# A change to a kernel

A Trainium2 kernel in raw Bass. Each change is traced through the code before it is run; then its result is given, and at the end why.

## The inputs

From the reference program:

~~~python
D_MODEL = 1024
BATCH = 1
SEQ = 512
DEPTH = 1
MIX_WIDTH = D_MODEL
ATTN_WIDTH = D_MODEL // 2
GDN_WIDTH = MIX_WIDTH - ATTN_WIDTH
DIFF_HEAD_DIM = 128
DIFF_QK_DIM = DIFF_HEAD_DIM // 2
DIFF_HEADS = ATTN_WIDTH // DIFF_HEAD_DIM
ATTN_BLOCK = 128
GDN_HEAD_DIM = 128
GDN_HEADS = GDN_WIDTH // GDN_HEAD_DIM
CONV_WIDTH = 4
GDN_CHUNK = 64
IN_COLS = 3 * ATTN_WIDTH + 4 * GDN_WIDTH + 2 * GDN_HEADS
N_KEYS = 128
N_EXPERTS = N_KEYS * N_KEYS
PEER_HEADS = 8
PEER_TOPK = 16
PEER_KEY_DIM = 256
PEER_HALF = PEER_KEY_DIM // 2
PEER_BLOCK = 128
MOD_CHUNKS = 6
NORM_EPS = 1e-6
NEG_INF = -1e30
kernel_name = "hymba_diffattn_gdn_peer_layer"
_drawn_inputs = setup_inputs
def setup_inputs(seed: int = 0) -> dict:
    key = jax.random.key(seed)
    ks = jax.random.split(key, 24)
    D = D_MODEL
    def nrm(k, shape, scale):
        return jax.random.normal(k, shape, jnp.float32) * scale
    dt = jnp.exp(jax.random.uniform(ks[10], (DEPTH, GDN_HEADS), jnp.float32,
                                    minval=math.log(1e-3), maxval=math.log(1e-1)))
    return {
        "x": nrm(ks[0], (BATCH, SEQ, D), 1.0),
        "c": nrm(ks[1], (BATCH, D), 1.0),
        "w_mod": nrm(ks[2], (DEPTH, D, MOD_CHUNKS * D), 0.5 * D ** -0.5),
        "b_mod": nrm(ks[3], (DEPTH, MOD_CHUNKS * D), 0.01),
        "pre_mix_gain": 1.0 + nrm(ks[4], (DEPTH, D), 0.02),
        "post_mix_gain": 1.0 + nrm(ks[5], (DEPTH, D), 0.02),
        "pre_ffn_gain": 1.0 + nrm(ks[6], (DEPTH, D), 0.02),
        "post_ffn_gain": 1.0 + nrm(ks[7], (DEPTH, D), 0.02),
        "w_in": nrm(ks[8], (DEPTH, D, IN_COLS), D ** -0.5),
        "conv_w": nrm(ks[9], (DEPTH, CONV_WIDTH, 3 * GDN_WIDTH), CONV_WIDTH ** -0.5),
        "a_log": jnp.log(jax.random.uniform(ks[11], (DEPTH, GDN_HEADS), jnp.float32,
                                             minval=1.0, maxval=16.0)),
        "dt_bias": dt + jnp.log(-jnp.expm1(-dt)),
        "lambda_q1": nrm(ks[12], (DEPTH, DIFF_QK_DIM), 0.1),
        "lambda_k1": nrm(ks[13], (DEPTH, DIFF_QK_DIM), 0.1),
        "lambda_q2": nrm(ks[14], (DEPTH, DIFF_QK_DIM), 0.1),
        "lambda_k2": nrm(ks[15], (DEPTH, DIFF_QK_DIM), 0.1),
        "attn_norm_gain": 1.0 + nrm(ks[16], (DEPTH, DIFF_HEAD_DIM), 0.02),
        "gdn_norm_gain": 1.0 + nrm(ks[17], (DEPTH, GDN_HEAD_DIM), 0.02),
        "w_out": nrm(ks[18], (DEPTH, MIX_WIDTH, D), MIX_WIDTH ** -0.5),
        "w_query": nrm(ks[19], (DEPTH, D, PEER_HEADS * PEER_KEY_DIM), D ** -0.5),
        "sub_keys": nrm(ks[20], (DEPTH, PEER_HEADS, 2, N_KEYS, PEER_HALF), PEER_HALF ** -0.5),
        "expert_down": nrm(ks[21], (DEPTH, N_EXPERTS, D), D ** -0.5),
        "expert_up": nrm(ks[22], (DEPTH, N_EXPERTS, D), D ** -0.5),
    }
def setup_inputs(seed=0):
    import zlib
    import numpy as np
    out = dict(_drawn_inputs(seed))
    spreads = {}
    factors = {'post_ffn_gain': 8.0, 'lambda_q2': 4.591, 'gdn_norm_gain': 3.018}
    for name, (base, spread) in spreads.items():
        noise = np.random.default_rng([zlib.crc32(name.encode()), seed]).standard_normal(out[name].shape)
        drawn = base * np.exp(spread * noise) if base else spread * noise
        out[name] = __import__('jax').numpy.asarray(drawn.astype(out[name].dtype))
    for name, factor in factors.items():
        out[name] = (out[name] * factor).astype(out[name].dtype)
    return out
~~~

## The kernel

This version passes the check below. Parts that the changes do not touch are left out, as marked.

~~~python
import math
from contextlib import ExitStack
import concourse.bass as bass
from concourse import mybir
F32 = mybir.dt.float32
F32R = mybir.dt.float32r
BF16 = mybir.dt.bfloat16
I32 = mybir.dt.int32
U32 = mybir.dt.uint32
ALU = mybir.AluOpType
ACT = mybir.ActivationFunctionType
AX_X = mybir.AxisListType.X
P = 128
D = 1024
SEQ = 512
KD = D // P
NB = SEQ // P
H = 4
HD = 128
QK = 64
CH = 128
NCH = SEQ // CH
CJ = 64
EPS = 1e-6
NEG = -1e30
LOG_FLOOR = -1e4
LOWEST = -3.4e38
LAMBDA_INIT = 0.8 - 0.6 * math.exp(0.0)
PH = 8
TOPK = 16
N_TILES = 128
T_VA, T_Z, T_KQ, T_GDN, T_OUT, T_QUERY = 0, 4, 8, 16, 28, 36
SLOT0 = T_KQ + 2
N_MOD = 48
T_DOWN = 52
T_UP = T_DOWN + N_TILES
T_ALL = T_UP + N_TILES
RAW = 4
SPLIT = 2
AHEAD = RAW + 2
WSLOT = 4
BEST = [9 + 24 * b for b in range(NB)]
NG = NB - 1
TD = NG * P
# ... lines 45 to 59 stand in the diff
WARM = 10
FINISH = (3, 0, 1, 2)
def mod_order(m):
    half, r = divmod(m, 24)
    return (3 * half + r % 2, r // 2) if r < 16 else (3 * half + 2, r - 16)
def build(nc, x, c, mod_tiles, mod_bias_col, gain_cols, in_tiles,
          ba_w, conv_col, a_log, dt_bias, lambdas, head_gain_cols, out_tiles, query_tiles, keys_t,
          expert_tiles, out):
    act_dram = nc.dram_tensor("act_scratch", (N_TILES, P, SEQ), F32).ap()
    gate_flat = nc.dram_tensor("gate_scratch", (CELLS + NG * P * PICKS,), F32).ap()
    gate_dram = gate_flat[0:CELLS].rearrange("(n p t) -> n p t", n=N_TILES, p=P)
    x1_dram = nc.dram_tensor("x1_scratch", (NB, P, D), F32).ap()
    with ExitStack() as ctx:
        def sem(name):
            return ctx.enter_context(nc.semaphore(name))
        cursor = [17408]
        def at(name, shape, dt, offset=None):
            size = 2 if dt == BF16 else 4
            for n in shape[1:]:
                size *= n
            offset = cursor[0] if offset is None else offset
            cursor[0] = offset + (size + 31) // 32 * 32
            assert cursor[0] <= 229344, (name, cursor[0])
            return nc.alloc_sbuf_tensor_at(name, shape, dt, offset=offset)
        ident = at("ident", [P, P], F32)
        acol = at("acol", [P, 2, KD], F32)
        bcol = at("bcol", [P, 2, KD], F32)
        gaincol = at("gaincol", [P, 4, KD], F32)
        modbcol = at("modbcol", [P, 6, KD], F32)
        small = at("small", [P, 64], F32)
        iota16 = at("iota16", [P, TOPK], BF16)
        iotaN = at("iotaN", [P, P], F32)
        gate_m_at = cursor[0]
        gate_m = at("gate_m", [P, D], F32)
        gate_f = at("gate_f", [P, D], F32)
        raw = at("raw", [P, RAW, D], F32)
        whi = at("whi", [P, SPLIT, D], F32R)
        wlo = at("wlo", [P, SPLIT, D], F32R)
        acts = cursor[0]
        act_hi = at("act_hi", [P, KD, SEQ], F32R)
        act_lo = at("act_lo", [P, KD, SEQ], F32R)
        phase = cursor[0]
# ... lines 102 to 107 left out
        cursor[0] -= 4 * D * 4
        onat = at("onat", [P, NB, D], F32, cursor[0] - 4 * D * 4)
        xs2 = at("xs2", [P, NB, D], F32, cursor[0] - 4 * D * 4)
        kq = cursor[0]
# ... lines 112 to 114 left out
        va_at = cursor[0]
        va = at("va", [P, NB, 512], F32)
        zs = at("zs", [P, NB, 512], F32)
        k_at = cursor[0] + 4 * SEQ * 4
        qkvT = at("qkvT", [P, 12, SEQ], F32)
        u = at("u", [P, NB, 512], F32, cursor[0] - 4 * SEQ * 4)
        t_base = cursor[0]
# ... lines 122 to 124 left out
        after_t = cursor[0]
# ... lines 126 to 136 left out
        ones = at("ones", [P, P], F32, cursor[0] - 512 * 4)
        mrow = at("mrow", [P, 576], F32, cursor[0] + 3 * P * 4)
# ... lines 139 to 154 left out
        egT = at("egT", [P, NB, 512], F32, cursor[0] - NB * 512 * 4)
# ... lines 156 to 168 left out
        def mask4(m):
            return masks[:, m, :].unsqueeze(1).to_broadcast([P, H, P])
# ... lines 171 to 176 left out
        eps_t = small[:, 0:1]
        ssq = small[:, 4:8]
        rstd = small[:, 8:12]
        ssq2 = small[:, 32:40]
        asm = small[:, 40:52].rearrange("p (s v) -> p s v", s=2)
        rx = small[:, 56:60]
        G_BETA, G_Y, G_AY, G_SP, G_LNB, G_A, G_DEC, G_BEXP, G_LOG = range(9)
        G_C, G_B = G_Y, G_AY
        QK_STEPS = (6, 7, 8, 9)
        VK_STEPS = (10, 12, 14, 16)
        V_STEPS = (6, 7, 8, 9)
        CONV_STEPS = {10: (2, 3, 4, 5), 11: (5, 6, 7, 8)}
        CROW_STEPS = (1, 4, 5)
        CEXP_STEPS = (2, 3, 5, 6)
        SUMS_AT = 10
        ROW_BANK = (3, 4, 5, 2)
        GRAM_BANK = (6, 0, 3, 4)
        T1_BANK = (5, 2, 3, 4)
        def g16(i):
            return gsm[:, 16 * i:16 * i + 16]
        g_last = gsm[:, 144:160]
        sums = gsm[:, 216:264]
        cum, cum_last, k_sums, q_sums = (gsm[:, 216 + 16 * i:232 + 16 * i] for i in range(4))
        o_ms = gsm[:, 176:208]
        def heads(g0):
            return o_ms.rearrange("p (b g) -> p b g", b=NB)[:, :, g0:g0 + 4]
        alog4 = gsm[:, 208:212]
        dt4 = gsm[:, 212:216]
        bank = [ctx.enter_context(nc.psum_tensor(f"bank{i}", [P, 512], F32)) for i in range(8)]
        cursor[0] = phase
        S = at("S", [P, NB, 2 * PH, P], F32)
        keys = at("keys", [P, 2 * PH, P], F32)
        qTs = at("qTs", [P, 2, SEQ], F32)
        hfl2 = at("hfl2", [P, 4, SEQ], F32)
        modf = at("modf", [P, 8, D], F32, phase + 32 * 1024)
        zeros = at("zeros", [P, NB * SEQ], F32, kq)
        cursor[0] = phase + 64 * 1024
        whi4 = at("whi4", [P, WSLOT, D], F32R)
        wlo4 = at("wlo4", [P, WSLOT, D], F32R)
        late = cursor[0]
# ... lines 217 to 224 stand in the diff
        posi = at("posi", [P, P], U32)
        posf = at("posf", [P, P], BF16)
        pick = at("pick", [P, 3, P], F32)
        gsum = at("gsum", [P, 2 * PH], F32)
        esp = at("esp", [P, P], F32)
        first_u = at("first_u", [P, P], U32)
        first_f = at("first_f", [P, P], F32)
        cell = at("cell", [P, P], F32)
# ... lines 233 to 238 stand in the diff
        coef = at("coef", [P, WSLOT, TD], F32)
        chi = at("chi", [P, WSLOT, TD], F32R)
        clo = at("clo", [P, WSLOT, TD], F32R)
        idx_row = at("idx_row", [P, P], U32)
        idx_act = at("idx_act", [P, P], U32)
        gsp = at("gsp", [P, P], F32)
        asp = at("asp", [P, P], F32)
        assert cursor[0] <= phase + 32 * 1024
        rows = at("rows", [P, ROWS, D], F32, phase + 32 * 1024)
        ysq = at("ysq", [P, NB, D], F32, phase + 32 * 1024)
        x1 = at("x1", [P, NB, D], F32, late)
        yo = at("yo", [P, NB, D], F32)
        ysp = at("ysp", [P, D], F32)
        csp = at("csp", [P, P], F32)
        tokcol = small[:, 60:64]
        s_raw = [sem(f"raw_landed{i}") for i in range(RAW)]
        s_hi = sem("split_hi_ready")
        s_lo = sem("split_lo_ready")
        s_used = sem("split_used")
        s_x = [sem(f"x_landed{b}") for b in range(NB)]
        s_crow = sem("c_landed")
        s_c = sem("consts_landed")
        s_hc = sem("head_consts_landed")
        s_modl = [sem(f"mod_then_act_landed{i}") for i in range(4)]
        s_modl += [sem(f"mod_then_gates_landed{i}") for i in range(4)]
        s_modu = sem("mod_used")
        s_pool = sem("pool_consts")
        s_xij = sem("masks_made")
        s_cc = sem("c_silu")
        s_cols = sem("mod_columns_read")
        s_ssq = sem("sum_of_squares")
        s_msq = sem("mean_square")
        s_rt = sem("root")
        s_rst = sem("inverse_root")
        s_xs = sem("x_scaled")
        s_xsd = sem("x_squared_then_scaled_by_vector")
        s_xcp = sem("x_transposed_copied")
        s_xs1 = sem("x1_scaled")
        s_xT = sem("x_transposed")
        s_hf = sem("h_float")
# ... lines 279 to 348 left out
        s_x1o = sem("x1_stored")
        s_key = sem("keys_landed")
        s_qT = sem("query_copied")
        s_qs = sem("key_scores")
        s_S = sem("key_scores_copied")
        s_act = sem("gelu_done")
# ... lines 355 to 392 left out
        def _(sp):
# ... lines 394 to 406 left out
            def load_raw(n, src):
                if n >= RAW:
                    sp.wait_ge(s_lo, n - RAW + 1)
# ... lines 410 to 438 left out
            for b in range(NB):
                sp.wait_ge(s_x1[b], 1)
                dq(x1_dram[b], xn[:, b, :]).then_inc(s_x1o, 16)
            sp.wait_ge(s_hlo, 2 * KD)
            sp.wait_ge(s_x1o, 16 * NB)
# ... lines 444 to 446 left out
            for n in range(AHEAD):
                load_raw(T_DOWN + n, expert_tiles[n])
            def down_tiles(t0, count):
                with sp.Fori(0, count // 4) as i:
                    for j in range(4):
                        t = i * 4 + (t0 + j)
                        sp.wait_ge(s_act, t + 1)
                        dq(act_dram[t], aout[:, j % 2, :]).then_inc(s_ast[j % 2], 16)
                        sp.wait_ge(s_lo, t + (T_DOWN + AHEAD - RAW + 1))
                        slot = (T_DOWN + AHEAD + j) % RAW
# ... lines 457 to 465 left out
            for r in range(2):
                sp.wait_ge(s_sct[r], 8 * PICKS * NG)
# ... lines 468 to 474 left out
            def up_tile(t, j, raw_more, gates_more):
                slot = (T_UP + AHEAD + j) % RAW
                if raw_more:
                    sp.wait_ge(s_lo, t + (T_UP + AHEAD - RAW + 1))
# ... lines 479 to 503 left out
        def _(pool):
# ... lines 505 to 511 left out
                   allow_small_or_imprecise_dtypes=True)
            g.iota(iota16[:], pattern=[[1, TOPK]], base=0, channel_multiplier=0,
                   allow_small_or_imprecise_dtypes=True)
            g.iota(iotaN[:], pattern=[[1, P]], base=0, channel_multiplier=0,
                   allow_small_or_imprecise_dtypes=True)
            g.iota(tokcol, pattern=[[P, NB]], base=0, channel_multiplier=1,
                   allow_small_or_imprecise_dtypes=True)
            g.drain()
            g.affine_select(out=ident[:], in_=ident[:], compare_op=ALU.not_equal, fill=1.0, base=0,
                            pattern=[[-1, P]], channel_multiplier=1).then_inc(s_pool, 1)
            def lo(n, j):
                pool.wait_ge(s_hi, n + 1)
                g.tensor_tensor(wlo[:, j % SPLIT, :], raw[:, j % RAW, :],
                                whi[:, j % SPLIT, :].bitcast(F32), ALU.subtract).then_inc(s_lo, 1)
            def lows(t0, t1):
                with pool.Fori(0, (t1 - t0) // RAW) as i:
                    for j in range(RAW):
                        lo(i * RAW + (t0 + j), t0 + j)
            def by_head(ap):
                return ap.rearrange("p (h n) -> p h n", h=H)
            pool.wait_ge(s_lo, T_KQ)
            lows(T_KQ, T_OUT)
            pool.wait_ge(s_sc, H * NB)
            g.memset(zeros[:], 0.0).then_inc(s_zm, 1)
            pool.wait_ge(s_kg, 2 * NB)
            pool.wait_ge(s_ce, NB)
            for t in range(NB):
                q = qkvT[:, 0:H, t * P:(t + 1) * P]
                last = g.tensor_tensor(q, q, by_head(egT[:, t, :]), ALU.mult)
            last.then_inc(s_qg, 1)
            for n in range(T_OUT, T_OUT + 2):
                lo(n, n)
            pool.wait_ge(s_uw, NB)
            for c in range(NCH - 1):
                pool.wait_ge(s_st, c + 1)
                g.tensor_tensor(by_head(carried), by_head(state[:]),
                                g_last[:, 4 * c:4 * c + 4].unsqueeze(2).to_broadcast([P, H, P]),
                                ALU.mult).then_inc(s_car, 1)
            for n in range(T_OUT + 2, T_QUERY):
                pool.wait_ge(s_hi, n + 1)
                h, l = out_weights(n)
# ... lines 553 to 559 stand in the diff
            act_cells = act_dram.rearrange("n p s -> (n p s)").unsqueeze(1)
            expert_rows = expert_tiles.rearrange("n p d -> (n p) d")
            gate_cells = gate_flat.unsqueeze(1)
            pool.wait_ge(s_zst, 16 * TD * P // (NB * SEQ))
            for b in range(NG):
                for k in range(PICKS):
                    if k % MGROUP == 0:
                        pool.wait_ge(s_mrg, (b * PICKS + k) // MGROUP + 1)
# ... lines 568 to 575 stand in the diff
                        in_=merged[:, b, k:k + 1], in_offset=None).then_inc(s_sct[q % 2], 16)
            def gather_acts(q):
                if q >= 2:
                    pool.wait_ge(s_csp, q - 1)
                for k in range(q * APICK, (q + 1) * APICK):
                    g.indirect_dma_start(
                        out=asp[:, k:k + 1], out_offset=None, in_=act_cells,
                        in_offset=bass.IndirectOffsetOnAxis(ap=idx_act[:, k:k + 1], axis=0)
                    ).then_inc(s_asp[q % 2], 16)
            def gather_rows(q):
                for k in range(q * APICK, (q + 1) * APICK):
                    if k >= ROWS:
                        pool.wait_ge(s_axpy, k - ROWS + 1)
                    g.indirect_dma_start(
                        out=rows[:, k % ROWS, :], out_offset=None, in_=expert_rows,
                        in_offset=bass.IndirectOffsetOnAxis(ap=idx_row[:, k:k + 1], axis=0)
                    ).then_inc(s_rowl[k % ROWS // 2], 16)
            pool.wait_ge(s_idx, 1)
            gather_rows(0)
            for r in range(2):
                pool.wait_ge(s_ast[r], 16 * (N_TILES // 2))
            gather_acts(0)
            for q in range(1, PICKS // APICK):
                gather_acts(q)
                gather_rows(q)
        @block.scalar
        def _(act):
            sc = nc.scalar
            def hi(n):
                raw_wait(act, n)
                if n >= T_DOWN:
                    sc.copy(whi4[:, n % WSLOT, :], raw[:, n % RAW, :]).then_inc(s_hi, 1)
                    return
                if n >= SPLIT:
                    act.wait_ge(s_used, n - SPLIT + 1)
                sc.copy(whi[:, n % SPLIT, :], raw[:, n % RAW, :]).then_inc(s_hi, 1)
            act.wait_ge(s_crow, 16)
            sc.activation(gate_f[:], c_row[:], ACT.Silu).then_inc(s_cc, 1)
            act.wait_ge(s_pool, 1)
            sc.activation(rx[:, 0:1], eps_t, ACT.Sqrt)
            for b in range(2):
# ... lines 617 to 626 left out
            def x_copied(k):
                act.wait_ge(s_xT, k + 1)
                sc.copy(qkvT[:, k, :], bank[k][:]).then_inc(s_xcp, 1)
            def h_made(k):
# ... lines 631 to 640 left out
                sc.copy(act_hi[:, k, :], wk[:, k % 4, :]).then_inc(s_hhi, 1)
# ... lines 642 to 651 left out
            sc.copy(baw_hi[:], baw[:]).then_inc(s_bas, 1)
# ... lines 653 to 661 left out
            def shifted(half, buf):
                for k in range(KD + 1):
# ... lines 664 to 671 left out
                    if k >= 1:
# ... lines 673 to 676 left out
                        sc.copy(act_hi[:, k - 1, :], buf[:, (k - 1) % 4, :]).then_inc(s_hhi, 1)
            hi(T_KQ)
            act.wait_ge(s_used, T_KQ - 1)
            for b in range(NB):
                sc.copy(va[:, b, :], bank[b][:]).then_inc(s_nat, 1)
# ... lines 682 to 711 left out
            def copy_t(i):
# ... lines 713 to 716 left out
                sc.copy(pT[:, i % 2, 0:n], bank[6][:, 0:n]).then_inc(s_ptc, 1)
            for s in range(T_OUT - SLOT0):
# ... lines 719 to 722 left out
                if s == H * NB:
                    act.wait_ge(s_used, T_OUT - 1)
                    sc.copy(v_copy[10][:], bank[T_OUT % 2][:]).then_inc(s_vc, 1)
# ... lines 726 to 752 left out
            sc.copy(v_copy[11][:], bank[(T_OUT - 1) % 2][:]).then_inc(s_vc, 1)
            def first_t(t):
                act.wait_ge(s_t1, t + 1)
                sc.copy(Tm[:, t, :], bank[T1_BANK[t]][:]).then_inc(s_td, 1)
# ... lines 757 to 773 left out
            for n in range(6 * NB):
# ... lines 775 to 778 left out
                if n < 5 * NB:
                    sc.copy(PM[:, t, :], bank[t % 2][:]).then_inc(s_pc, 1)
                else:
                    sc.copy(PM[CJ:P, t, 0:H * CJ], bank[t % 2][CJ:P, 0:H * CJ]).then_inc(s_pc, 1)
# ... lines 783 to 799 left out
                if 2 <= n < 5 * NB + 2:
                    m = n - 2
                    act.wait_ge(s_tr, m + 1)
                    sc.copy(TT[:, m % NB, :], bank[4 + m % 2][:]).then_inc(s_tc, 1)
            for t in range(NB):
# ... lines 805 to 807 left out
                sc.copy(u[:, t, :], bank[2 * (t % 2)][:])
                sc.copy(wT[:, t, :], bank[2 * (t % 2) + 1][:]).then_inc(s_uwc, 1)
            def gate_copy(g):
                act.wait_ge(s_gsp, g + 1)
                for half in range(2):
                    last = sc.copy((gate_m, gate_f)[g][:, half * 512:(half + 1) * 512],
# ... lines 814 to 822 left out
            for c in range(NCH):
                act.wait_ge(s_qkv, c + 1)
                sc.copy(onat[:, c, 512:1024], bank[2 + c % 2][:]).then_inc(s_oc, 1)
# ... lines 826 to 834 left out
            def out_hi(n):
                raw_wait(act, n)
                if n >= T_OUT + 4:
                    act.wait_ge(s_used, n - 3)
                sc.copy(out_weights(n)[0][:], raw[:, n % RAW, :].rearrange("p (a n) -> p a n", a=2)
                        ).then_inc(s_hi, 1)
            out_hi(T_OUT + 2)
            out_hi(T_OUT + 3)
            for k in range(4, KD):
                o_rounded(k)
                if k % 2 == 0:
                    out_hi(T_OUT + 2 + k // 2)
            def y_square(b, half):
                return sc.activation(osq[:, (2 * b + half) * 512:(2 * b + half + 1) * 512],
                                     bank[4 * half + b][:], ACT.Square,
                                     accum_out=ssq2[:, 2 * b + half:2 * b + half + 1])
            out_hi(T_OUT + 6)
            out_hi(T_OUT + 7)
            for b in range(NB):
                y_square(b, 0).then_inc(s_yqa, 1)
            def x1_scale(b):
                act.wait_ge(s_rx, b + 1)
                sc.mul(xs2[:, b, :], xn[:, b, :], rx[:, b:b + 1]).then_inc(s_xs, 1)
            def x1_sqrt(b):
                act.wait_ge(s_msq, b + 1)
                sc.activation(rx[:, b:b + 1], rx[:, b:b + 1], ACT.Sqrt).then_inc(s_rt, 1)
            for b in range(NB):
                if b < NB - 1:
                    act.wait_ge(s_yb, b + 1)
                else:
                    act.wait_ge(s_used, T_QUERY)
                y_square(b, 1).then_inc(s_yq, 1)
                if b >= 1:
                    x1_sqrt(b - 1)
                act.wait_ge(s_ym, b + 1)
                sc.activation(rstd[:, b:b + 1], rstd[:, b:b + 1], ACT.Sqrt).then_inc(s_yr, 1)
                if b >= 1:
                    x1_scale(b - 1)
                act.wait_ge(s_x1[b], 1)
                sc.activation(osq[:, b * D:(b + 1) * D], xn[:, b, :], ACT.Square,
                              accum_out=ssq[:, b:b + 1]).then_inc(s_ssq, 1)
            x1_sqrt(NB - 1)
# ... lines 877 to 888 stand in the diff
                sc.copy(whi4[:, n % WSLOT, :], raw[:, n % RAW, :]).then_inc(s_hi, 1)
            def gelu_of(i, j, t0, guarded=True):
                act.wait_ge(s_used, i * 4 + (T_DOWN + t0 + j + 1))
                if guarded:
                    act.wait_ge(s_ast[j % 2], i * 32 + 16 * ((t0 + j) // 2))
                sc.activation(aout[:, j % 2, :], bank[DOWN_BANK[j]][:], ACT.Gelu).then_inc(s_act, 1)
            def down_tiles(t0, count):
                with act.Fori(0, count // 4) as i:
                    for j in range(4):
                        hi_of_down(i, j, t0)
                        gelu_of(i, j, t0)
            def picked_exp(b):
                act.wait_ge(s_best, b + 1)
                sc.activation(pick[:, 2, :], best[:].rearrange("p h k -> p (h k)"),
                              ACT.Exp).then_inc(s_gexp, 1)
            hi(T_DOWN + 2)
            for j in range(4):
                hi_of_down(0, j, 0)
                gelu_of(0, j, 0, j >= 2)
            at_tile = 4
            for b in range(NB):
                down_tiles(at_tile, BEST[b] - 1 - at_tile)
                at_tile = BEST[b] - 1
                picked_exp(b)
            down_tiles(at_tile, GATE_TILE - at_tile)
            gate_copy(1)
            down_tiles(GATE_TILE, N_TILES - 4 - GATE_TILE)
            def round_coef(t, j):
                act.wait_ge(s_cf, t + 1)
                sc.copy(chi[:, j % WSLOT, :], coef[:, j % WSLOT, :]).then_inc(s_chi, 1)
            for j in range(4):
                hi_of_down(0, j, N_TILES - 4)
                gelu_of(0, j, N_TILES - 4)
                if j >= 1:
                    round_coef(j - 1, j - 1)
            def up_ahead(t, i, j, more):
                if more:
                    act.wait_ge(s_used, t + T_UP)
                    round_coef(t + 3, j + 3)
                    n = T_UP + 3 + j
                    act.wait_ge(s_raw[n % RAW], i * 16 + 16 * (n // RAW + 1))
                    sc.copy(whi4[:, n % WSLOT, :], raw[:, n % RAW, :]).then_inc(s_hi, 1)
# ... lines 931 to 934 left out
            def out_square(b, half):
                w = slice(half * 512, (half + 1) * 512)
                return sc.activation(ysq[:, b, w], ysp[:, w] if b == NG else bank[2 * b + half][:],
                                     ACT.Square, accum_out=ssq2[:, 2 * b + half:2 * b + half + 1])
            for n, b in enumerate(FINISH):
                for half in range(2):
                    if b < NG:
                        act.wait_ge(s_yb, NB - 1 + 2 * b + half + 1)
                    elif half == 0:
                        act.wait_ge(s_axpy, PICKS)
# ... lines 945 to 951 left out
        def _(pe):
            mm = nc.tensor.matmul
            def split_wait(n):
                pe.wait_ge(s_lo, n + 1)
# ... lines 956 to 1059 left out
            def rows_of(column, t, to):
                for h in range(H):
                    last = mm(to[:, hs(h)], g16(column)[:, 4 * t + h:4 * t + h + 1].to_broadcast([P, P]),
# ... lines 1063 to 1223 left out
            def gate_row(g):
                for k in range(KD):
                    last = mm(bank[GATE_BANK[g] + k // 4][:, blk(k % 4)],
                              gcol[:, g, k:k + 1].to_broadcast([P, P]), ident[:], start=True, stop=True)
# ... lines 1228 to 1314 left out
            def key_scores(n):
# ... lines 1316 to 1318 left out
                if n >= 2:
                    pe.wait_ge(s_S, n - 1)
# ... lines 1321 to 1323 left out
                last.then_inc(s_qs, 1)
# ... lines 1325 to 1332 left out
            def down_tile(i, j, free):
                t = i * 4 + j
                pe.wait_ge(s_lo, t + (T_DOWN + 1))
                if free:
                    pe.wait_ge(s_act, t - 3)
                column_tile(j, bank[DOWN_BANK[j]], None, whi4, wlo4)
            for j in range(4):
                if DOWN_BANK[j] == 4:
                    pe.wait_ge(s_S, 16)
# ... lines 1342 to 1361 left out
            def up_tile(t, j, start):
                pe.wait_ge(s_lo, t + (T_UP + 1))
                pe.wait_ge(s_clo, t + 1)
                for b in range(NG):
                    if start and b == 2:
                        pe.wait_ge(s_act, N_TILES)
# ... lines 1368 to 1377 left out
            for b in range(NG):
                for half in range(2):
                    for t in range(N_TILES - LAST, N_TILES):
                        if b == 0 and half == 0:
                            pe.wait_ge(s_lo, t + (T_UP + 1))
# ... lines 1383 to 1386 left out
        def _(dve):
            v = nc.vector
            tt, ts, stt = v.tensor_tensor, v.tensor_scalar, v.scalar_tensor_tensor
            def bc(ap16, t):
                return ap16[:, 4 * t:4 * t + 4].unsqueeze(2).to_broadcast([P, H, P])
# ... lines 1392 to 1406 left out
            tt(masks[:, MT:MT + 6, :], masks[:, MT:MT + 6, :],
               lt.unsqueeze(1).to_broadcast([P, 6, P]), ALU.mult)
# ... lines 1409 to 1437 left out
            def weight_low(n):
                dve.wait_ge(s_hi, n + 1)
                tt(wlo[:, n % SPLIT, :], raw[:, n % RAW, :], whi[:, n % SPLIT, :].bitcast(F32),
                   ALU.subtract).then_inc(s_lo, 1)
# ... lines 1442 to 1506 left out
            tt(th(g16(G_Y)), ba[:, :, 4:8], dt4.unsqueeze(1).to_broadcast([P, NB, H]), ALU.add)
# ... lines 1508 to 1516 left out
            stt(out=th(g16(G_LOG)), in0=th(g16(G_SP)), scalar=-1.0,
                in1=alog4.unsqueeze(1).to_broadcast([P, NB, H]), op0=ALU.mult, op1=ALU.mult)
# ... lines 1519 to 1598 left out
            def first_inverse(t):
                tt(by_head(TT[:, t, :]), ident[:].unsqueeze(1).to_broadcast([P, H, P]),
# ... lines 1601 to 1672 left out
            for b in range(NB):
                o = by_head(onat[:, b, 0:512])
                tt(o, o, o_ms[:, 8 * b:8 * b + 4].unsqueeze(2).to_broadcast([P, H, P]),
# ... lines 1676 to 1684 left out
            def normed_heads(t):
# ... lines 1686 to 1690 left out
                tt(by_head(o), by_head(o), rows.unsqueeze(2).to_broadcast([P, H, P]),
# ... lines 1692 to 1721 left out
                dve.wait_ge(s_yq, b + 1)
                tt(rstd[:, b:b + 1], ssq2[:, 2 * b:2 * b + 1], ssq2[:, 2 * b + 1:2 * b + 2], ALU.add)
                v.drain()
                ts(rstd[:, b:b + 1], rstd[:, b:b + 1], 1.0 / D, EPS, ALU.mult, ALU.add).then_inc(s_ym, 1)
            def block_root(b):
                dve.wait_ge(s_yr, b + 1)
                v.reciprocal(rstd[:, b:b + 1], rstd[:, b:b + 1])
                v.drain()
            def y_by_gate(b, half):
                w = slice(half * 512, (half + 1) * 512)
                tt(xs2[:, b, w], bank[4 * half + b][:], gate_m[:, w], ALU.mult)
            def x1_mean(b):
                dve.wait_ge(s_ssq, 3 + b)
                ts(rx[:, b:b + 1], ssq[:, b:b + 1], 1.0 / D, EPS, ALU.mult, ALU.add).then_inc(s_msq, 1)
            def x1_root(b):
                dve.wait_ge(s_rt, 2 + b)
                v.reciprocal(rx[:, b:b + 1], rx[:, b:b + 1]).then_inc(s_rx, 1)
            for b in range(NB):
                dve.wait_ge(s_yqa, b + 1)
                y_by_gate(b, 0)
            dve.wait_ge(s_xr, 16 * NB)
            for b in range(NB):
                if b >= 1:
                    x1_mean(b - 1)
                block_mean(b)
                y_by_gate(b, 1)
                if b >= 1:
                    x1_root(b - 1)
                block_root(b)
                stt(out=xn[:, b, :], in0=xs2[:, b, :], scalar=rstd[:, b:b + 1], in1=xn[:, b, :],
                    op0=ALU.mult, op1=ALU.add).then_inc(s_x1[b], 1)
            x1_mean(NB - 1)
            x1_root(NB - 1)
            v.drain()
            ts(xs2[:, NB - 1, :], xn[:, NB - 1, :], rx[:, NB - 1:NB], None, ALU.mult).then_inc(s_xs1, 1)
            for k in range(0, KD, 2):
                dve.wait_ge(s_xT, KD + k + 2)
                if k >= 4:
                    v.drain()
                ts(hfl2[:, (k + 1) % 4, :], bank[4 + (k + 1) % 4][:], acol[:, 1, k + 1:k + 2], bcol[:, 1, k + 1:k + 2],
# ... lines 1762 to 1773 stand in the diff
                    dve.wait_ge(s_hi, n + 1)
                    tt(wlo4[:, n % WSLOT, :], raw[:, n % RAW, :], whi4[:, n % WSLOT, :].bitcast(F32),
                       ALU.subtract).then_inc(s_lo, 1)
                    split[0] += 1
            def top16(lists, between):
                half = len(lists) // 2
                def maxima(part, w):
                    for vals, _, src in part:
                        v.max(vals[:, w], src)
                def places(part, w):
                    for vals, idx, src in part:
                        v.max_index(idx[:, w], vals[:, w], src)
                def struck(part):
                    for vals, _, src in part:
                        v.match_replace(out=src, in_to_replace=vals[:, 0:8], in_values=src,
                                        imm_value=LOWEST)
                first, second = slice(0, 8), slice(8, 16)
                maxima(lists, first)
                splits(between[0])
                v.drain()
                places(lists[:half], first)
                splits(between[1])
                places(lists[half:], first)
                splits(between[2])
                v.drain()
                struck(lists[:half])
                splits(between[3])
                struck(lists[half:])
                splits(between[4])
                v.drain()
                maxima(lists, second)
                splits(between[5])
                v.drain()
                places(lists[:half], second)
                splits(between[6])
                places(lists[half:], second)
                splits(between[7])
            def sparse_picks():
                ts(idx_row[:], esp[:], float(N_TILES * P), None, ALU.add)
                ts(idx_act[:], esp[:], float(SEQ), tokcol[:, NG:NB], ALU.mult, ALU.add)
                v.tensor_copy(gsp[:], pick[:, 2, :]).then_inc(s_idx, 1)
# ... lines 1815 to 1820 stand in the diff
                v.tensor_copy(first_f[:], first_u[:])
                stt(out=spare[:], in0=spare[:], scalar=float(CELLS + b * P * (PICKS - 1)), in1=cell[:],
                    op0=ALU.add, op1=ALU.subtract)
                v.drain()
                tt(first_f[:], first_f[:], iotaN[:], ALU.not_equal)
                v.drain()
                tt(spare[:], spare[:], first_f[:], ALU.mult)
                v.drain()
                tt(idx_cell[:, b, :], cell[:], spare[:], ALU.add)
                junk = cand[:].rearrange("p h n -> p (h n)").rearrange("p (k n) -> p k n", n=P)
                for k in range(PICKS):
                    if k % 16 == 0:
                        v.drain()
                    last = stt(out=junk[:, k % 16, :], in0=esp[:], scalar=esp[:, k:k + 1], in1=pick[:, 2, :],
# ... lines 1835 to 1855 stand in the diff
                assert split[0] == T_DOWN + BEST[b] + 1, (b, split[0] - T_DOWN)
                tt(best[:], best[:], gsum[:, 0:PH].unsqueeze(2).to_broadcast([P, PH, TOPK]),
                   ALU.subtract).then_inc(s_best, 1)
                flat = match[:].rearrange("p h k a -> p (h k) a")
                for m, (op, arg) in enumerate([(ALU.logical_shift_right, 4), (ALU.bitwise_and, 15)]):
                    ts(posi[:], pos[:], arg, None, op)
                    v.drain()
                    v.tensor_copy(posf[:], posi[:])
                    v.drain()
                    tt(flat, posf[:].unsqueeze(2).to_broadcast([P, P, TOPK]),
                       iota16[:].unsqueeze(1).to_broadcast([P, P, TOPK]), ALU.is_equal)
                    splits(1)
                    v.drain()
                    half = topf[:].rearrange("p (h c) k -> p h c k", c=2)[:, :, m, :]
                    tt(match[:], match[:], half.unsqueeze(2).to_broadcast([P, PH, TOPK, TOPK]), ALU.mult)
                    splits(1)
                    v.drain()
                    v.tensor_reduce(pick[:, m, :], flat, AX_X, ALU.add)
                v.drain()
                stt(out=esp[:], in0=pick[:, 0, :], scalar=float(P), in1=pick[:, 1, :],
                    op0=ALU.mult, op1=ALU.add)
                splits(1)
                dve.wait_ge(s_gexp, b + 1)
                g3 = pick[:, 2, :].rearrange("p (h k) -> p h k", h=PH)
                v.tensor_reduce(gsum[:, PH:2 * PH], g3, AX_X, ALU.add)
                v.drain()
# ... lines 1882 to 1888 stand in the diff
                else:
                    for m in range(40, N_MOD):
                        mod_tile(m)
                        if m % 3 == 0:
# ... lines 1893 to 1900 stand in the diff
            def coef_of(t):
                j = t % RAW
                dve.wait_ge(s_ain[j], AIN0 + 16 * (t // RAW + 1))
                dve.wait_ge(s_gin[j], GIN0 + 16 * (t // RAW + 1))
                tt(coef[:, t % WSLOT, :], a_in[:, j, :], g_in[:, j, :], ALU.mult).then_inc(s_cf, 1)
            def clo_of(t):
                dve.wait_ge(s_chi, t + 1)
                tt(clo[:, t % WSLOT, :], coef[:, t % WSLOT, :], chi[:, t % WSLOT, :].bitcast(F32),
                   ALU.subtract).then_inc(s_clo, 1)
            def add_row(k):
                q = k // APICK
                if k % APICK == 0:
                    w = slice(k, k + APICK)
                    dve.wait_ge(s_asp[q % 2], 16 * APICK * (q // 2 + 1))
                    tt(csp[:, w], asp[:, w], gsp[:, w], ALU.mult).then_inc(s_csp, 1)
                v.drain()
                dve.wait_ge(s_rowl[k % ROWS // 2], 32 * (k // ROWS + 1))
                c = csp[:, k:k + 1]
                if k == 0:
                    ts(ysp[:], rows[:, 0, :], c, None, ALU.mult).then_inc(s_axpy, 1)
                else:
                    stt(out=ysp[:], in0=rows[:, k % ROWS, :], scalar=c, in1=ysp[:], op0=ALU.mult,
                        op1=ALU.add).then_inc(s_axpy, 1)
            for t in range(4):
                coef_of(t)
            v.drain()
            for t in range(3):
                splits(1)
                clo_of(t)
            v.drain()
            coef_of(4)
            added = 0
            for t in range(N_TILES - 3):
                clo_of(t + 3)
                while added < min(PICKS, (t - 4) * 11 // 10):
                    add_row(added)
                    added += 1
                splits(1)
                if t + 5 < N_TILES:
                    coef_of(t + 5)
            while added < PICKS:
                add_row(added)
                added += 1
            def finish(n):
                b = FINISH[n]
                def by_gate(half):
                    w = slice(half * 512, (half + 1) * 512)
                    tt(yo[:, b, w], ysp[:, w] if b == NG else bank[2 * b + half][:], gate_f[:, w], ALU.mult)
# ... lines 1949 to 1967 left out
def kernel(**inputs):
# ... lines 1969 to 1988 left out
    arrays = {
# ... lines 1990 to 2006 left out
        "keys_t": a["sub_keys"][0].reshape(2 * PH, P, P).transpose(2, 0, 1),
# ... lines 2008 to 2019 left out
~~~

## The check

Each version is built for the chip and then run in the instruction-level simulator with its race detector on. The run must end, and the outputs must be finite and agree with the reference within bounds. A version can fail by a data race, a semaphore race, a deadlock, NaN or inf, wrong values, a read of memory that it has not written, or a refusal by the build. The simulator fills memory that was never written with NaN and refuses most reads of bytes that still belong to an earlier tile.

## Change 1, to the kernel above

~~~diff
--- before.py
+++ after.py
@@ -45,15 +45,15 @@
 ROWS = 8
 PICKS = PH * TOPK
 APICK = 8
-MGROUP = 32
+MGROUP = 16
 DOWN_BANK = (6, 7, 4, 5)
 GATE_TILE = 116
 GATE_BANK = (4, 0)
 ASQ_STEPS = (1, 4, 7, 8)
 CELLS = N_TILES * P * TD
 SGROUP = 8
-PER_TILE = 4
-FIRST_PACED = 14
+FIRST_PACED, LAST_PACED = 15, 123
+POOL_DOWN = 4
 LAST = 2
 EARLY = 32
 GDN_ORDER = (4, 5, 6, 7, 0, 1, 2, 3, 8, 9, 10, 11)
@@ -217,8 +217,6 @@
         aout = at("aout", [P, 2, SEQ], F32)
         cand = at("cand", [P, PH, 256], F32)
         match = at("match", [P, PH, TOPK, TOPK], BF16)
-        top = at("top", [P, 2 * PH, TOPK], F32)
-        topi = at("topi", [P, 2 * PH, TOPK], U32)
         topf = at("topf", [P, 2 * PH, TOPK], BF16)
         best = at("best", [P, PH, TOPK], F32)
         pos = at("pos", [P, P], U32)
@@ -233,6 +231,9 @@
         spare = at("spare", [P, P], F32)
         idx_cell = at("idx_cell", [P, NG, P], U32)
         merged = at("merged", [P, NG, P], F32)
+        top = at("top", [P, NB, 2 * PH, TOPK], F32)
+        topi = at("topi", [P, NB, 2 * PH, TOPK], U32)
+        assert cursor[0] <= 228704
         cursor[0] = phase
         a_in = at("a_in", [P, RAW, TD], F32)
         g_in = at("g_in", [P, RAW, TD], F32)
@@ -553,7 +554,7 @@
                 g.tensor_tensor(l[:], raw[:, n % RAW, :].rearrange("p (a n) -> p a n", a=2),
                                 h[:].bitcast(F32), ALU.subtract).then_inc(s_lo, 1)
             lows(T_QUERY, T_DOWN)
-            for n in range(T_DOWN, T_DOWN + 2):
+            for n in range(T_DOWN, T_DOWN + POOL_DOWN):
                 pool.wait_ge(s_hi, n + 1)
                 g.tensor_tensor(wlo4[:, n % WSLOT, :], raw[:, n % RAW, :],
                                 whi4[:, n % WSLOT, :].bitcast(F32), ALU.subtract).then_inc(s_lo, 1)
@@ -568,8 +569,10 @@
                     q = (b * PICKS + k) // SGROUP
                     if k % SGROUP == 0 and q >= 2:
                         pool.wait_ge(s_sct[q % 2], 16 * SGROUP * (q // 2))
-                    if (b * PICKS + k) % PER_TILE == 0:
-                        pool.wait_ge(s_act, FIRST_PACED + (b * PICKS + k) // PER_TILE)
+                    paced = [FIRST_PACED + m * (LAST_PACED - FIRST_PACED) // (NG * PICKS)
+                             for m in (b * PICKS + k - 1, b * PICKS + k)]
+                    if paced[1] > paced[0] or (b, k) == (0, 0):
+                        pool.wait_ge(s_act, paced[1])
                     g.indirect_dma_start(
                         out=gate_cells,
                         out_offset=bass.IndirectOffsetOnAxis(ap=idx_cell[:, b, k:k + 1], axis=0),
@@ -877,12 +880,21 @@
             hi(T_QUERY)
             hi(T_QUERY + 1)
             shifted(1, hfl2)
+            def scores_copied(n):
+                act.wait_ge(s_qs, n + 1)
+                sc.copy(S[:, :, n, :], bank[4 + n % 2][:].rearrange("p (b n) -> p b n", b=NB)
+                        ).then_inc(s_S, 1)
             for n in range(16):
                 act.wait_ge(s_used, T_QUERY + n + 1)
                 if n >= 2:
                     act.wait_ge(s_qs, n - 1)
                 sc.copy(qTs[:, n % 2, :], bank[n % 4][:]).then_inc(s_qT, 1)
+                if n == 0:
+                    act.wait_ge(s_x1o, 16 * NB)
+                else:
+                    scores_copied(n - 1)
                 hi(T_QUERY + n + 2)
+            scores_copied(15)
             def hi_of_down(i, j, t0):
                 n = T_DOWN + 3 + t0 + j
                 act.wait_ge(s_raw[n % RAW], i * 16 + 16 * (n // RAW + 1))
@@ -1762,12 +1774,7 @@
                    ALU.mult, ALU.add).then_inc(s_hfo, 1)
                 low(1, k, hfl2)
                 low(1, k + 1, hfl2)
-            dve.wait_ge(s_x1o, 16 * NB)
-            for n in range(16):
-                dve.wait_ge(s_qs, n + 1)
-                v.tensor_copy(S[:, :, n, :], bank[4 + n % 2][:].rearrange("p (b n) -> p b n", b=NB)
-                              ).then_inc(s_S, 1)
-            split = [T_DOWN + 2]
+            split = [T_DOWN + POOL_DOWN]
             def splits(count):
                 for _ in range(count):
                     n = split[0]
@@ -1815,6 +1822,8 @@
             def merge(b):
                 for k in range(0, PICKS, 8):
                     v.max_index(first_u[:, k:k + 8], esp[:, k:k + 8], esp[:])
+                    if k == 64:
+                        splits(1)
                 ts(cell[:], esp[:], float(TD), tokcol[:, b:b + 1], ALU.mult, ALU.add)
                 ts(spare[:], iotaN[:], float(P), tokcol[:, b:b + 1], ALU.mult, ALU.add)
                 v.drain()
@@ -1835,21 +1844,22 @@
                                op0=ALU.is_equal, op1=ALU.mult, accum_out=merged[:, b, k:k + 1])
                     if k % MGROUP == MGROUP - 1:
                         last.then_inc(s_mrg, 1)
-                    if k % 16 == 15:
+                    if k % 10 == 9:
                         splits(1)
+            def first_lists(n):
+                dve.wait_ge(s_S, n + 1)
+                top16([(top[:, b, n, :], topi[:, b, n, :], S[:, b, n, :]) for b in range(NB)], (0,) * 8)
             def retrieve(b):
-                lists = [(top[:, n, :], topi[:, n, :], S[:, b, n, :]) for n in range(2 * PH)]
-                top16(lists, (1, 1, 0, 1, 0, 1, 1, 0))
-                v.drain()
-                v.tensor_copy(topf[:], topi[:])
+                v.drain()
+                v.tensor_copy(topf[:], topi[:, b, :, :])
                 for h in range(PH):
                     tt(cand[:, h, :].rearrange("p (a c) -> p a c", a=TOPK),
-                       top[:, 2 * h, :].unsqueeze(2).to_broadcast([P, TOPK, TOPK]),
-                       top[:, 2 * h + 1, :].unsqueeze(1).to_broadcast([P, TOPK, TOPK]), ALU.add)
+                       top[:, b, 2 * h, :].unsqueeze(2).to_broadcast([P, TOPK, TOPK]),
+                       top[:, b, 2 * h + 1, :].unsqueeze(1).to_broadcast([P, TOPK, TOPK]), ALU.add)
                 splits(1)
                 v.drain()
                 top16([(best[:, h, :], pos[:, h * TOPK:(h + 1) * TOPK], cand[:, h, :]) for h in range(PH)],
-                      (0, 0, 1, 0, 0, 0, 1, 0) if b == 0 else (1, 0, 1, 0, 1, 0, 1, 0))
+                      (1, 0, 1, 0, 1, 1, 1, 0))
                 v.drain()
                 v.tensor_copy(gsum[:, 0:PH], best[:, :, 0])
                 v.drain()
@@ -1882,7 +1892,6 @@
                 v.reciprocal(gsum[:, PH:2 * PH], gsum[:, PH:2 * PH])
                 v.drain()
                 tt(g3, g3, gsum[:, PH:2 * PH].unsqueeze(2).to_broadcast([P, PH, TOPK]), ALU.mult)
-                splits(1)
                 v.drain()
                 if b < NG:
                     merge(b)
@@ -1893,8 +1902,9 @@
                             splits(1)
                     gate_columns(1)
                     sparse_picks()
-            dve.wait_ge(s_lo, T_DOWN + 2)
-            v.drain()
+            for n in range(2 * PH):
+                first_lists(n)
+            dve.wait_ge(s_lo, T_DOWN + POOL_DOWN)
             for b in range(NB):
                 retrieve(b)
             splits(T_UP - split[0])
~~~

### Trace

1. Hunks in order.
 - MGROUP 32→16. PER_TILE goes; LAST_PACED and POOL_DOWN=4 arrive.
 - `top`/`topi` gain an NB axis and move behind `merged`.
 - Pool makes four low parts of `wlo4`, not two.
 - Scatter pacing on `s_act` is recomputed.
 - The S copies, their `s_S` increments and the `s_x1o` wait move from the Vector engine to ACT.
 - `merge` gains a split at k==64 and splits on k%10.
 - `first_lists` replaces the per-block first top16; the `between` tuples change; one `splits(1)` goes.
 - The `s_lo` wait becomes T_DOWN+4, and a drain after it goes.

2. Space. From 17408: the small constants through `small` end at 18624, iota16 18656, iotaN 19168, gates 27360, raw 43744, whi/wlo 60128, act_hi/act_lo 92896 = phase. `late` = 92896+98304 = 191200. Relative to `late`: aout 4096, cand 12288, match 16384, topf 16896, best 17408, pos 17920, posi 18432, posf 18688, pick 20224, gsum 20288, esp 20800, first_u, first_f, cell and spare 22848, idx_cell 24384, merged 25920, top 30016, topi 34112. The end is 225312, below 228704, so the new assert holds.

3. Do later tenants collide? `yo` covers late+16384..32768 and `ysp` 32768..36864, so `ysp` covers the tail of `topi`. The last reader of `topi` is `v.tensor_copy(topf[:], topi[:, b, :, :])` in retrieve(3); `ysp` is written much later on the same engine, behind drains. `x1` still covers exactly aout, cand and match, as in the old layout.

4. Earlier tenants of bytes late+27968 to late+34112, newly used in this period, lie mostly in left-out lines. `first_lists` waits `s_S` ≥ n+1, hence on ACT's score copy and PE's key score, which follow the out projection. MATMULs complete in program order, the Trainium skill's TensorE page says, and ACT is FIFO. ACT's and PE's earlier uses are therefore over. A constant kept there throughout cannot be seen; the 228704 bound is consistent with constants above it.

5. Split counts against `assert split[0] == T_DOWN + BEST[b] + 1`. Start 4; `first_lists` adds none; retrieve(0) adds 1 after cand and 1+1+1+1+1 in top16, giving 10 = 9+1. After the assert: two passes of two, one after esp, one at k==64, and k = 9,19,…,119, which is 12: 18 in all. The next retrieve adds 6, total 24: 34 = 33+1. Likewise 58 and 82. All four asserts hold.

6. Can picked_exp deadlock? At its call for b=0, ACT has finished tiles 0..7 and issued hi through T_DOWN+10. The Vector engine needs hi through T_DOWN+9 before `s_best`. It does not stall; the margin repeats every 24.

7. Start of down. In the score loop ACT makes hi through T_QUERY+17 = T_DOWN+1, then `hi(T_DOWN + 2)`, then `hi_of_down(0,0,0)` makes T_DOWN+3 before the first gelu. Pool's four waits are thus met without needing PE. Only then does the Vector engine, behind `dve.wait_ge(s_lo, T_DOWN + POOL_DOWN)`, increment `s_lo` itself, so the two incrementers are ordered. Its first split, T_DOWN+4, rewrites slot 0 after hi of that tile, which ACT issues after gelu 0 waited for `s_used` of tile 0.

8. Pool's slots 2 and 3 of `wlo4`: does an older reader remain? The write follows `s_hi` of T_DOWN+3 and T_DOWN+4, issued after `scores_copied(15)`, so PE's and ACT's phase work is behind it. Slot bytes 0..3 are distinct, and raw slots are released only by `s_lo`.

9. S over `xn`. Removed waits: `s_x1o` and `s_qs`. ACT waits `s_x1o` at n==0, before `scores_copied(0)` at n==1. Each copy waits `s_qs` n+1. The Vector engine's own last reads of `xn` feed xs2, the transpose, then act_hi/act_lo and so the queries; `s_qs` covers them through PE.

10. ACT loop against PE. At n=1: used T_QUERY+2, qT 1, scores 0, hi T_QUERY+3. Score 0 needs qT 0, made earlier. Middle, n=8: scores 7 need qT 7 (done) and, by `pe.wait_ge(s_S, n - 1)`, s_S ≥ 6, met by scores 5 at step 6. PE's tile 9 has hi from step 7. Last: n=15 copies 14, then 15 follows the loop. PE's interleaving line is left out; both score-after-own-tile and score-after-next-tile run. Banks 4 and 5 are reused only after `s_S`, and down waits `s_S` 16 for bank 4.

11. Could the new ACT wait for `s_x1o` at n=0 block SP? The x1 stores need `s_x1[b]` only, but query loads may precede them in left-out lines. Before that wait ACT has made hi through T_QUERY+1, so `s_lo` reaches 38 and loads through tile 41 can issue. In the old program, the chain from score 0 already required `s_x1o` before ACT passed n=4, so most query loads must follow the stores. Only a placement of tiles 42–45 before the stores would newly hang; no printed line shows that placement.

12. `first_lists(n)`: four lists, half = 2. max, drain, max_index, drain, match_replace, drain, max, drain, max_index. Different n touch different S, top and topi slices. `retrieve` opens with `v.drain()` before reading topi, which replaces the removed drain and also covers cand's reuse as `junk`. The Vector page warns that a short read-after-write on one engine is stale without separation; the drain supplies it. Shapes [P,16,16] match topf.

13. Merge groups: increment at k%16==15, Pool waits group+1 at k%16==0: values 1..8, 9..16, 17..24, all reached. Pacing: m=0 gives 15, m=192 gives 69, m=383 gives 15+107=122, below 128. Gelu does not wait on scatters in the printed lines, so Pool's wait ends.

14. Reuse of `best`, `pick`: the `s_gexp` wait precedes the next retrieve's overwrite, and ACT's next exp waits for the next `s_best`, issued behind merge's reads. sparse_picks overwrites S's tail only after every S read on the same engine.

15. No fault was found on printed lines. The riskiest new access is ACT's S write over `xn`, closed by `act.wait_ge(s_x1o, 16 * NB)`; the remaining doubt is SP's hidden load order. The forecast is a pass.

Verdict before the run: it passes the check (chance of passing: 82 in 100).

### Result

The version passed the check. It also gave the right result on a Trainium2 chip.

## Why change 1 passed

A near version failed with a data race:

~~~text
RaceCondition: Single-core race (core 0)
WRITE(cand_121) without proper synchronization with prior op WRITE(cand_121) which is DVE instruction #1102, but this WRITE is only synchronized with DVE instructions through #1101.
[cut]
~~~

From that version to this one:

~~~diff
--- before.py
+++ after.py
@@ -1851,4 +1851,5 @@
                 top16([(top[:, b, n, :], topi[:, b, n, :], S[:, b, n, :]) for b in range(NB)], (0,) * 8)
             def retrieve(b):
+                v.drain()
                 v.tensor_copy(topf[:], topi[:, b, :, :])
                 for h in range(PH):
@@ -1904,5 +1905,4 @@
             for n in range(2 * PH):
                 first_lists(n)
-            v.drain()
             dve.wait_ge(s_lo, T_DOWN + POOL_DOWN)
             for b in range(NB):
~~~

The place most easily broken is `cand`, which `merge(b)` reuses as `junk`. It ends with `stt(out=junk[:, k % 16, :], ...)` for k = 112 to 127. The last printed drain in that loop comes at k = 112, before those sixteen writes. The next `retrieve` writes `cand[:, h, :]` with `tt`; h = 0 covers columns 0 to 255, which are junk slots 0 and 1.

Before the change, `retrieve` first ran `top16(lists, ...)` and a `v.drain()`, so several drains lay between. The change moves that top16 ahead into `first_lists`, leaving only a copy to `topf`. The `v.drain()` that opens `retrieve` restores the order in every block.

The near version drained once, before the block loop, which covers only `retrieve(0)`. Its message names two writes to `cand`: the earlier is DVE instruction #1102, and the later is ordered behind the Vector engine only through #1101. The printed code writes `cand` only from that engine. The earlier one, #1102, is likely the k = 112 `stt`, just behind that drain; the later is likely the h = 0 `tt`.

The rule comes from the message: the checker wants Vector-engine writes to the same bytes ordered. The Trainium skill's PSUM page says a drain waits for the engine to go fully idle; its VectorE page measures unwaited same-engine read-after-write, not write-after-write. The near version on a chip: not run.

The trace in hindsight. Step 12 decided it: the opening `v.drain()` "also covers cand's reuse as `junk`", which is the pair likely behind the near version's message. It gave that only a clause, and did not trace the last sixteen junk writes into the next block. Two statements are too wide, though neither changes the verdict. Step 11's "most query loads must follow the stores" does not follow from its chain: before ACT passes n=4 it has made hi through tile 41, so that chain lets loads through tile 45 issue, and it forces only tiles 46 to 51, six of the sixteen, behind the stores. Step 7's "without needing PE" holds only for PE's down tiles, since the hi copies of T_DOWN and T_DOWN+1 stand in the score loop behind `s_used` and `s_qs`. The byte total 225312, the split counts 10, 34, 58 and 82, and the pacing values 15, 69 and 122 recount correctly. Steps 4, 9, 10 and 11 rested partly on left-out lines: old tenants of the grown `topi` bytes, the place of `xn`, PE's interleaving and SP's load order. The pass settles for the simulator that the hidden load order does not hang and that no race was found there; the chip run also ended with the right result.

To carry over. When a change hoists work out of a per-block routine, list the drains that leave with it and check each buffer that the previous block's tail writes and the next block's head rewrites; one drain before the block loop covers only the first block.
